# A change to a kernel

A Trainium2 kernel in Tile. Each change is traced through the code before it is run; then its result is given, and at the end why.

## The inputs

From the reference program:

~~~python
D_MODEL = 2048
BATCH = 1
SEQ = 512
DEPTH = 1
HEAD_DIM = 128
D_ATTN = D_MODEL // 2
N_ATTN_HEADS = D_ATTN // HEAD_DIM
D_GMLP = D_MODEL - D_ATTN
N_GMLP_HEADS = D_GMLP // HEAD_DIM
D_MIX = D_ATTN + D_GMLP
CHUNK = 128
Q_BLOCK = 128
D_FF = 4 * D_MODEL
D_IN_PROJ = 3 * D_ATTN + N_ATTN_HEADS + 2 * D_GMLP
EPS = 1e-6
kernel_name = "hymba_fox_gmlp_hybrid_block"
_first_inputs = setup_inputs
_narrow_inputs = setup_inputs
~~~

The reference program's inputs, by name, type and shape:

~~~text
x: float32 [1, 512, 2048]
norm_mix_g: float32 [1, 2048]
w_in: float32 [1, 2048, 5128]
b_f: float32 [1, 8]
gmlp_ln_g: float32 [1, 1024]
gmlp_ln_b: float32 [1, 1024]
w_s: float32 [1, 8, 128, 128]
b_s: float32 [1, 8, 128]
attn_out_g: float32 [1, 1024]
gmlp_out_g: float32 [1, 1024]
w_out: float32 [1, 2048, 2048]
norm_ffn_g: float32 [1, 2048]
w_ff1: float32 [1, 2048, 8192]
w_ff2: float32 [1, 8192, 2048]
norm_final_g: float32 [2048]
~~~

## The kernel

This version passes the check below. Parts that the changes do not touch are left out, as marked.

~~~python
import math
from contextlib import ExitStack
import concourse.bass as bass
from concourse import mybir
from concourse.masks import make_identity
from concourse._compat import with_exitstack
F32 = mybir.dt.float32
F32R = mybir.dt.float32r
BF16 = mybir.dt.bfloat16
AF = mybir.ActivationFunctionType
ALU = mybir.AluOpType
AX = mybir.AxisListType
PE = mybir.EngineType.PE
P = 128
D = 2048
S = 512
NT = S // P
KT = D // P
DA = 1024
H = 8
DFF = 8192
NU = DFF // 512
# ... lines 23 to 26 left out
G_MIX, G_OUT, G_FFN, B_S, B_F, G_LAST = 0, 16, 32, 48, 56, 57
AHEAD = 3
@with_exitstack
def hybrid_block(ctx, tc, xT, win, wf_in, wout, w1, w2, cols_in, ln_in, ws_in, out):
    nc = tc.nc
    const = ctx.enter_context(tc.tile_pool(name="const", bufs=1))
# ... lines 33 to 52 stand in the diff
        return ps_mm.tile([P, 512], F32, tag="mm", name=name)
    def ax(name, which=0):
        return ps_ax.tile([P, 512], F32, tag=f"ax{which}", name=name)
    def f(ap):
        return ap.bitcast(F32)
    warm = t2("warm").bitcast(BF16)[:, 0:512]
    nc.vector.memset(warm, 0.0)
    nc.scalar.copy(sm.tile([P, 1], F32, tag="rs", name="act_warm"), warm[:, 0:1])
# ... lines 61 to 67 left out
    nc.gpsimd.memset(one_col, 1.0)
    mask = const.tile([P, P], F32, name="mask")
    nc.gpsimd.memset(mask, 0.0)
    nc.gpsimd.affine_select(out=mask, in_=mask, pattern=[[-1, P]], compare_op=ALU.is_ge,
                            fill=MASKED, base=0, channel_multiplier=1)
    cols = const.tile([P, 73], F32, name="cols")
# ... lines 74 to 81 stand in the diff
    def load_x(k, n, eng=None):
        (eng or nc.sync).dma_start(out=xr[k // 4][:, k % 4:k % 4 + n, :], in_=xT[k:k + n].rearrange("k p c -> p k c"))
    def split_x(k):
        t = xr[k // 4][:, k % 4, :]
        nc.scalar.copy(xh[k], t)
        nc.vector.tensor_tensor(xl[k], t, f(xh[k]), ALU.subtract)
    def square_x(k):
        t = xr[k // 4][:, k % 4, :]
        if k == 0:
            nc.scalar.activation(ss1, t, AF.Square)
        else:
            nc.scalar.activation(t, t, AF.Square)
            nc.gpsimd.tensor_tensor(ss1, ss1, t, ALU.add)
# ... lines 95 to 102 stand in the diff
        inv_root(r, pr[:, 0:NT], n, NT)
    def spread_parts(r, name):
        dg, dh, dl = t2(f"dg_{name}"), t2(f"dh_{name}", F32R), t2(f"dl_{name}", F32R)
        for tb in range(NT):
            nc.vector.tensor_scalar(dg[:, tb * P:(tb + 1) * P], ident, r[:, tb:tb + 1], None, ALU.mult)
        nc.scalar.copy(dh, dg)
        nc.vector.tensor_tensor(dl, dg, f(dh), ALU.subtract)
        return dh, dl
    def spread(dst, dh, dl, name):
        pb = ax(f"pb_{name}", 1)
# ... lines 113 to 115 left out
    def mm3(ps, ah, al, bh, bl, start, stop):
        nc.tensor.matmul(ps, lhsT=ah, rhs=bh, start=start, stop=False)
        nc.tensor.matmul(ps, lhsT=ah, rhs=bl, start=False, stop=False)
        nc.tensor.matmul(ps, lhsT=al, rhs=bh, start=False, stop=stop)
    def split_w(raw, gcol, name, pool, tags):
        wh = pool.tile([P, 512], F32R, tag=tags[0], name=f"wh_{name}")
        wl = pool.tile([P, 512], F32R, tag=tags[1], name=f"wl_{name}")
        if gcol is None:
            nc.scalar.copy(wh, raw)
            nc.vector.tensor_tensor(wl, raw, f(wh), ALU.subtract)
        else:
            g = cols[:, gcol:gcol + 1]
            nc.scalar.activation(wh, raw, AF.Copy, scale=g)
            nc.vector.scalar_tensor_tensor(wl, raw, g, f(wh), ALU.mult, ALU.subtract)
        return wh, wl
    def load_pair(src, name, parts=1):
        raw = raw_pool.tile([P, 2, 512], F32, tag="raw", name=f"raw_{name}")
        flat = raw.rearrange("p a b -> p (a b)")
        for i in range(parts):
            c = slice(i * 1024 // parts, (i + 1) * 1024 // parts)
# ... lines 136 to 138 left out
    def unit(name, src, piece, nk, gcol, act, feature_major, done, pre=None, split=None, post=None):
        units.append(dict(name=name, src=src, piece=piece, nk=nk, gcol=gcol, act=act,
                          feature_major=feature_major, done=done, pre=pre, split=split,
                          post=post))
    tasks = []
    def start_task(gen, wait=1):
        tasks.append([wait, gen])
    def tick():
        for t in list(tasks):
            t[0] -= 1
            if t[0] <= 0:
                try:
                    t[0] = next(t[1])
                except StopIteration:
                    tasks.remove(t)
    def run_units():
        steps = [(u, k) for u in units for k in range(u["nk"])]
        ready, raws = {}, {}
        def prepare(i):
            u, k = steps[i]
            if u["pre"]:
                u["pre"](k)
            if k % 2 == 0:
                raws[0] = load_pair(u["src"][u["piece"] + k // 2], f"{u['name']}_{k}", 2 if u["pre"] and i == 0 else 1)
            if u["split"]:
                u["split"](k)
            ready[i] = split_w(raws[0][:, k % 2, :], None if u["gcol"] is None else u["gcol"] + k,
                               f"{u['name']}_{k}", w_pool, ("wh", "wl"))
            if u["post"]:
                u["post"](k)
        n = 0
        for i, (u, k) in enumerate(steps):
# ... lines 171 to 175 left out
            wh, wl = ready.pop(i)
            ah, al = u["act"](k)
            for m in range(4):
                c = slice(m * P, (m + 1) * P)
                first, last = k == 0, k == u["nk"] - 1
# ... lines 181 to 188 left out
    def xact(k):
# ... lines 190 to 198 left out
    def v_done(half):
        def done(ps):
            vh, vl = s8(f"vh{half}", F32R), s8(f"vl{half}", F32R)
            for tb in range(NT):
                r = r1[:, tb:tb + 1]
                nc.scalar.activation(vh[:, tb, :], ps[tb], AF.Copy, scale=r)
                nc.vector.scalar_tensor_tensor(vl[:, tb, :], ps[tb], r, f(vh[:, tb, :]), ALU.mult, ALU.subtract)
            v_half[half] = (vh, vl)
            if half == 0:
                gates()
# ... lines 209 to 266 left out
    attn_h, attn_l = [None] * 2, [None] * 2
    def qk_done(u):
        def done(ps):
            qkh, qkl = s8(f"qkh{u}", F32R), s8(f"qkl{u}", F32R)
            for m in range(4):
                t = t2(f"qkt{u}_{m}")
                nc.vector.scalar_tensor_tensor(t, ps[m], 1.0 / math.sqrt(128.0) if m < 2 else 1.0, rB,
                                               ALU.mult, ALU.mult)
                nc.scalar.copy(qkh[:, m, :], t)
                nc.vector.tensor_tensor(qkl[:, m, :], t, f(qkh[:, m, :]), ALU.subtract)
            qk[u] = (qkh, qkl)
            heads.append(2 * u)
            heads.append(2 * u + 1)
# ... lines 280 to 288 left out
    def head_task(h):
# ... lines 290 to 299 left out
        nc.vector.tensor_tensor(nFm.rearrange("p (t c) -> p t c", c=P), pB.rearrange("p (t c) -> p t c", c=P),
                                mask.unsqueeze(1).broadcast_to([P, NT, P]), ALU.add)
        p = {}
        def scores(qb):
            n = (qb + 1) * P
            q = slice(qb * P, n)
            pS = ax(f"pS{h}_{qb}")
            mm3(pS[:, 0:n], qkh[:, i, q], qkl[:, i, q], qkh[:, 2 + i, 0:n], qkl[:, 2 + i, 0:n], True, True)
            p[qb] = t2(f"p{h}_{qb}")
            mx = sm.tile([P, 2], F32, tag="mx", name=f"mx{h}_{qb}")
            m = mx[:, 0:1]
            if qb:
                nc.vector.tensor_tensor_reduce(p[qb][:, 0:qb * P], pS[:, 0:qb * P], nFk[:, 0:qb * P], 1.0, -3.0e38,
                                               ALU.add, ALU.max, accum_out=m)
            nc.vector.tensor_tensor_reduce(p[qb][:, q], pS[:, q], nFm[:, q], 1.0, m if qb else -3.0e38,
                                           ALU.add, ALU.max, accum_out=mx[:, 1:2])
            nFc = nFq[:, qb, h:h + 1]
            nc.vector.tensor_scalar(m, mx[:, 1:2], nFc, None, ALU.subtract)
            nc.vector.tensor_scalar(m, m, -1.0, nFc, ALU.mult, ALU.subtract)
            rs = sm.tile([P, 1], F32, tag="rs", name=f"rs{h}_{qb}")
            nc.scalar.activation(p[qb][:, 0:n], p[qb][:, 0:n], AF.Exp, bias=m, accum_out=rs)
            nc.vector.reciprocal(rs, rs)
            nc.vector.tensor_scalar(p[qb][:, 0:n], p[qb][:, 0:n], rs, None, ALU.mult)
        def transposes(qb):
            q = slice(qb * P, (qb + 1) * P)
            pT = ax(f"pT{h}_{qb}", 1)
            for kb in range(qb + 1):
                nc.tensor.transpose(pT[:, kb * P:(kb + 1) * P], p[qb][:, kb * P:(kb + 1) * P], ident)
            pTv = pT.rearrange("p (k c) -> p k c", c=P)[:, 0:qb + 1, :]
            nc.scalar.copy(pth[:, 0:qb + 1, q], pTv)
            nc.vector.tensor_tensor(ptl[:, 0:qb + 1, q], pTv, f(pth[:, 0:qb + 1, q]), ALU.subtract)
        scores(0)
        yield 1
        scores(1)
# ... lines 334 to 340 stand in the diff
        transposes(1)
        yield 1
        transposes(2)
        yield 1
        transposes(3)
        yield 3
        vh, vl = v_half[h // 4]
        pO = ax(f"pO{h}", 1)
        for kb in range(NT):
            c = slice(kb * P, S)
            mm3(pO[:, c], vh[:, kb, hc], vl[:, kb, hc], pth[:, kb, c], ptl[:, kb, c], kb == 0, kb == NT - 1)
        if h % 4 == 0:
            attnT[h // 4] = s8(f"attnT{h // 4}")
        a = attnT[h // 4][:, h % 4, :]
        nc.scalar.copy(a, pO)
        if h == 0:
            attnT["ss"] = const.tile([P, 512], F32, tag="ssum", name="ssa")
            nc.gpsimd.tensor_tensor(attnT["ss"], a, a, ALU.mult)
        else:
            sq = t2(f"sqa{h}")
            nc.gpsimd.tensor_tensor(sq, a, a, ALU.mult)
            nc.gpsimd.tensor_tensor(attnT["ss"], attnT["ss"], sq, ALU.add)
        if h == H - 1:
            yield 3
            r = sm.tile([P, NT], F32, tag="rt", name="rt_attn")
            sum_inv_root(r, attnT["ss"], DA, "attn")
            parts = spread_parts(r, "attn")
            yield 5
            spread(rA, *parts, "attn")
    def attn_split_task():
        for c in range(2):
            attn_h[c], attn_l[c] = s8(f"ah{c}", F32R), s8(f"al{c}", F32R)
            for j in range(4):
                nc.scalar.copy(attn_h[c][:, j, :], attnT[c][:, j, :])
                nc.vector.tensor_tensor(attn_l[c][:, j, :], attnT[c][:, j, :], f(attn_h[c][:, j, :]), ALU.subtract)
                yield 1
    def gelu_take(ps, dst):
        for tb in range(NT):
            nc.scalar.activation(dst[:, tb, :], ps[tb], AF.Copy, scale=r1[:, tb:tb + 1])
    def gelu_twice(z, name):
        w = t2(f"w{name}")
        nc.scalar.activation(w, z, AF.Square)
        nc.vector.scalar_tensor_tensor(w, w, 1.0 / GELU_B, z, ALU.add, ALU.mult)
        nc.scalar.activation(w, w, AF.Tanh, scale=GELU_C * GELU_B)
        nc.vector.scalar_tensor_tensor(z, w, 1.0, z, ALU.add, ALU.mult)
# ... lines 386 to 390 left out
    def spatial_weight(h):
        ws = sm.tile([P, P], F32, tag="sel", name=f"ws{h}", bufs=2)
        wsh = sm.tile([P, P], F32R, tag="wsh", name=f"wsh{h}", bufs=2)
        wsl = sm.tile([P, P], F32R, tag="wsl", name=f"wsl{h}", bufs=2)
# ... lines 395 to 397 left out
        nc.scalar.copy(wsh, ws)
        nc.vector.tensor_tensor(wsl, ws, f(wsh), ALU.subtract)
        gate_w[h] = wsh, wsl
    def zv_done(c):
        def done(ps):
            gv[c] = s8(f"gv{c}")
            gelu_take(ps, gv[c])
            start_task(zv_task(c))
        return done
    def zv_task(c):
        if c == 0:
            gate_w["ln"] = s8("ln")
            nc.scalar.dma_start(out=gate_w["ln"], in_=ln_in.broadcast_to([P, 4, 512]))
        for tb in range(NT):
            gelu_twice(gv[c][:, tb, :], f"zv{c}_{tb}")
            nc.vector.bn_stats(bn[:, tb, c, :], gv[c][:, tb, :])
            yield 1
# ... lines 415 to 420 left out
        yield 1
        for cc in range(2):
            gvh[cc], gvl[cc] = s8(f"gvh{cc}", F32R), s8(f"gvl{cc}", F32R)
            for tb in range(NT):
                g = gv[cc][:, tb, :]
                nc.vector.scalar_tensor_tensor(g, g, mv[:, tb, 0:1], ln[:, cc, :], ALU.subtract, ALU.mult)
                nc.vector.scalar_tensor_tensor(g, g, rstd[:, tb:tb + 1], ln[:, 2 + cc, :], ALU.mult, ALU.add)
                nc.scalar.copy(gvh[cc][:, tb, :], g)
                nc.vector.tensor_tensor(gvl[cc][:, tb, :], g, f(gvh[cc][:, tb, :]), ALU.subtract)
                yield 1
    ssg = const.tile([P, NT, 2], F32, name="ssg")
    rg = const.tile([P, NT], F32, name="rg")
    rG = const.tile([P, 512], F32, tag="rB", name="rG")
# ... lines 434 to 440 stand in the diff
    def mix_task(c, u):
        def mix(j):
            h = 4 * c + j
            hc = slice(j * P, (j + 1) * P)
            pm = ax(f"pm{h}").rearrange("p (t c) -> p t c", c=P)
            wsh, wsl = gate_w[h]
            mm3(pm, wsh, wsl, gvh[c][:, :, hc], gvl[c][:, :, hc], True, True)
            nc.vector.scalar_tensor_tensor(u[:, :, hc], pm, cols[:, B_S + h:B_S + h + 1], u[:, :, hc],
                                           ALU.add, ALU.mult)
        def turn(j):
            if j == 0:
                gm_h[c], gm_l[c] = s8(f"gh{c}", F32R), s8(f"gl{c}", F32R)
            pg = ax(f"pg{c}_{j}", 1 - j % 2)
            for tb in range(NT):
                nc.tensor.transpose(pg[:, tb * P:(tb + 1) * P], u[:, tb, j * P:(j + 1) * P], ident)
            nc.scalar.copy(gm_h[c][:, j, :], pg)
            nc.vector.tensor_tensor(gm_l[c][:, j, :], pg, f(gm_h[c][:, j, :]), ALU.subtract)
        for tb in range(NT):
            gelu_twice(u[:, tb, :], f"zu{c}_{tb}")
            spatial_weight(4 * c + tb) if tb < 2 else None
            yield 1
        yield 2
        mix(0)
        spatial_weight(4 * c + 2)
        yield 1
        mix(1)
        spatial_weight(4 * c + 3)
        yield 2
        mix(2)
        yield 1
# ... lines 471 to 474 left out
        yield 2
        turn(1)
        yield 1
        turn(2)
        for tb in range(NT):
            nc.scalar.activation(t2(f"sqg{c}_{tb}"), u[:, tb, :], AF.Square, accum_out=ssg[:, tb, c:c + 1])
        if c == 1:
            nc.vector.tensor_reduce(rg, ssg, axis=AX.X, op=ALU.add)
            inv_root(rg, rg, DA, NT, 4.0 * EPS)
            parts = spread_parts(rg, "gm")
        yield 1
        turn(3)
        if c == 1:
            yield 4
            spread(rG, *parts, "gm")
    oa = {}
    ffn = {}
    part = {}
# ... lines 493 to 499 stand in the diff
                nc.vector.tensor_tensor(o, ps[m], rA, ALU.mult)
                nc.gpsimd.tensor_tensor(o, o, f(xh[k]), ALU.add)
                nc.gpsimd.tensor_tensor(o, o, f(xl[k]), ALU.add)
# ... lines 503 to 518 stand in the diff
                else:
# ... lines 520 to 525 stand in the diff
    r2 = const.tile([P, NT], F32, name="r2")
    x2d = [dram.tile([P, NT, 512], F32, name=f"x2d{c}") for c in range(4)]
# ... lines 528 to 534 stand in the diff
            nc.sync.dma_start(out=x2d[c][:, :, m * P:(m + 1) * P], in_=xt.rearrange("p (t c) -> p t c", c=P))
# ... lines 536 to 651 stand in the diff
        def prepare(i):
# ... lines 653 to 671 stand in the diff
        def add_ps(c, op=ALU.add):
            def how(t, ps):
# ... lines 674 to 697 stand in the diff
            a = acc[th, q]
            for t in range(2):
                tb = 2 * th + t
                nc.vector.scalar_tensor_tensor(a[:, t, :], a[:, t, :], r2[:, tb:tb + 1], x2l[:, t, :],
                                               ALU.mult, ALU.add)
                nc.scalar.activation(x2l[:, t, :], a[:, t, :], AF.Square, accum_out=sums[:, tb, q:q + 1])
        def finish(th):
            tbs = slice(2 * th, 2 * th + 2)
            r = rl[:, tbs]
            nc.vector.tensor_reduce(r, sums[:, tbs, :], axis=AX.X, op=ALU.add)
            inv_root(r, r, D, 2)
            for q in range(4):
                for t in range(2):
                    a, rt = acc[th, q][:, t, :], rl[:, 2 * th + t:2 * th + t + 1]
                    if t:
                        nc.scalar.activation(a, a, AF.Copy, scale=rt)
                    else:
# ... lines 715 to 721 stand in the diff
                        for t in range(2):
                            c = 2 * jj + j
                            nc.tensor.transpose(ps[:, j * 256 + t * P:j * 256 + (t + 1) * P],
                                                acc[th, q][:, t, c * P:(c + 1) * P], ident)
                    for j in range(2):
                        k = 4 * q + 2 * jj + j
                        g = cols[:, G_LAST + k:G_LAST + k + 1]
                        d = y[:, 2 * jj + j, :]
                        if j:
                            nc.vector.tensor_scalar(d, ps[:, 256:512], g, None, ALU.mult)
                        else:
                            nc.scalar.activation(d, ps[:, 0:256], AF.Copy, scale=g)
                nc.sync.dma_start(out=out[q * 512:(q + 1) * 512, th * 256:(th + 1) * 256].rearrange("(m p) c -> p m c", p=P),
                                  in_=y)
                if q == 1:
                    yield 1
        banks, kept = {}, {}
        def evacuate(x, p):
            kc, n = units2[x]
            first, end = kc == 0, kc == LAST
            o = order_of(x)
            name = f"{x}_{p}"
            lo, hi = 2 * n, 2 * n + 1
            X, Y, Z = banks["X"], banks.get("Y"), banks.get("Z")
            def done(c):
                if end:
                    settle(*c, x2_for[c])
            if p == P1:
                kept[1], how = keep(f"k1_{x}")
                take(X, how)
                if end:
                    for c in ((0, lo), (0, hi), (1, hi), (1, lo)):
                        x2_for[c] = load_x2(*c)
            elif p == P2:
                add_kept((0, lo), kept[1], first, Y, ALU.add, ALU.add)
                done((0, lo))
            elif p == P6:
                kept[2], how = keep(f"k2_{x}")
                take(X, how)
            elif p == P5:
                kept[5], how = keep(f"k5_{x}")
                take(Z, how)
            elif p == P7:
                add_kept((1, hi), kept[5], first, X, ALU.subtract, ALU.add)
                if o is final:
                    take(X, add_ps((1, lo)))
                done((1, hi))
            elif p == P3:
                add_kept((0, hi), kept[2], first, Z, ALU.add, ALU.subtract)
                done((0, hi))
                if o is final:
                    start_task(finish(0), 1)
            elif p == P4:
                b = banks["W"] if o is final else X
                if first:
                    take(b, lambda t, ps: nc.scalar.copy(acc[1, lo][:, t, :], ps))
                else:
                    take(b, add_ps((1, lo)))
# ... lines 780 to 791 stand in the diff
        n_ready = 3
        for i, (x, p, h) in enumerate(groups):
            while n_ready < len(groups) and n_ready <= i + 2:
# ... lines 795 to 804 stand in the diff
                chain, new = "W", True
            if h == 0 and new:
                banks[chain] = [mm(f"b{chain}{x}_{t}") for t in range(2)]
            wh, wl = ready.pop(i)
            a = facs[kc, p]
            for j in range(2):
                for t in range(2):
                    c = slice(j * 256 + t * P, j * 256 + (t + 1) * P)
                    ah, al = a[:, h, c], a[:, h, 512 + j * 256 + t * P:512 + j * 256 + (t + 1) * P]
                    bh, bl = wh[:, j * 512:(j + 1) * 512], wl[:, j * 512:(j + 1) * 512]
                    start, stop = new and h == 0 and j == 0, h == 1 and j == 1
                    for w, (l, r) in enumerate(((ah, bh), (ah, bl), (al, bh))):
                        nc.tensor.matmul(banks[chain][t], lhsT=l, rhs=r, start=start and w == 0,
                                         stop=stop and w == 2, skip_group_check=True)
            if h == 1:
                evacuate(x, p)
                if n == 1:
                    load_factor(kc + 1, p)
            tick()
        while tasks:
            tick()
    def first_load(k):
# ... lines 827 to 829 left out
        elif k % 2 == 0:
            load_x(k, 2)
    def first_post(k):
# ... lines 833 to 837 left out
        if k == KT - 1:
            start_task(norm1_task(), AHEAD)
    def in_unit(i, name, feature_major, done, *hooks):
        unit(name, win, 8 * i, KT, G_MIX, xact, feature_major, done, *hooks)
# ... lines 842 to 849 left out
    in_unit(8, "zu0", False, zu_done(0))
    in_unit(9, "zu1", False, zu_done(1))
    def a_unit(c):
        unit(f"oa{c}", wout, 8 * c, 8, G_OUT,
             lambda k: (attn_h[k // 4][:, k % 4, :], attn_l[k // 4][:, k % 4, :]), True, a_done(c))
# ... lines 855 to 876 stand in the diff
    return w.reshape(k // 256, 2, P, c // 512, 512).transpose(3, 0, 2, 1, 4).reshape(-1, P, 1024)
def kernel(**inputs):
    import numpy as _np
    import concourse.bacc as _bacc
    import concourse.tile as _tile
# ... lines 882 to 893 left out
    forget = _np.zeros((1, P), a["b_f"].dtype)
    forget[0, 0:H] = forget[0, 32:32 + H] = a["b_f"][0]
    laid = {
        "xT": a["x"][0].T.reshape(KT, P, S),
        "win": _pieces(_np, _np.concatenate(order, axis=1)),
        "wf": w_in[:, 3 * DA:z0].reshape(KT, P, H).transpose(1, 0, 2),
        "wout": _pieces(_np, a["w_out"][0]),
        "w1": _pieces(_np, a["w_ff1"][0]),
        "w2": a["w_ff2"][0].reshape(NU, 2, 2, P, 4, 512).transpose(0, 4, 1, 3, 2, 5).reshape(-1, P, 1024),
        "cols": _np.concatenate([_np.concatenate(columns).reshape(56, P), forget, a["norm_final_g"].reshape(KT, P)]).T,
# ... lines 904 to 917 left out
~~~

## The check

Each version is built for the chip and then run in the instruction-level simulator with its race detector on. The run must end, and the outputs must be finite and agree with the reference within bounds. A version can fail by a data race, a semaphore race, a deadlock, NaN or inf, wrong values, a read of memory that it has not written, or a refusal by the build. The simulator fills memory that was never written with NaN and refuses most reads of bytes that still belong to an earlier tile. Tile gives a tile its slot at its first write; tiles of one tag take their slots in the order in which the code first writes them, while other ready work may be reordered; a deadlock over slots is found when the kernel is built.

## Change 1, to the kernel above

~~~diff
--- before.py
+++ after.py
@@ -33,20 +33,20 @@
     sm = ctx.enter_context(tc.tile_pool(name="sm", bufs=4))
     raw_pool = ctx.enter_context(tc.tile_pool(name="raw_pool", bufs=4))
     dram = ctx.enter_context(tc.tile_pool(name="dram", bufs=1, space=bass.MemoryType.DRAM))
-    early = ExitStack()
-    def early_pool(name, bufs):
-        return early.enter_context(tc.tile_pool(name=name, bufs=bufs, side="right", reuse_waits="tile"))
-    b_pool = ctx.enter_context(tc.tile_pool(name="b_pool", bufs=1))
-    xs_stack = ExitStack()
-    w_pool = xs_stack.enter_context(tc.tile_pool(name="w_pool", bufs=4, reuse_waits="tile"))
-    xs_pool = xs_stack.enter_context(tc.tile_pool(name="xs_pool", bufs=32, reuse_waits="tile"))
-    s8_pool = early_pool("s8_pool", 10)
-    t2_pool = early_pool("t2_pool", 7)
+    left_stack, right_stack = ExitStack(), ExitStack()
+    def pool(name, bufs, side, stack=ctx):
+        return stack.enter_context(tc.tile_pool(name=name, bufs=bufs, side=side, reuse_waits="tile"))
+    w_pool = pool("w_pool", 4, "left")
+    sl_pool = pool("sl_pool", 8, "left", left_stack)
+    sx_pool = pool("sx_pool", 2, "right")
+    b_pool = pool("b_pool", 1, "right", right_stack)
+    t2_pool = pool("t2_pool", 7, "right", right_stack)
+    sr_pool = pool("sr_pool", 8, "right", right_stack)
     ps_mm = ctx.enter_context(tc.tile_pool(name="ps_mm", bufs=6, space=bass.MemoryType.PSUM))
     ps_ax = ctx.enter_context(tc.tile_pool(name="ps_ax", bufs=1, space=bass.MemoryType.PSUM))
     ctx.enter_context(tc.manual_schedule(engines={PE}))
-    def s8(name, dtype=F32):
-        return s8_pool.tile([P, 4, 512], dtype, tag="s8", name=name)
+    def s8(name, dtype=F32, where=None):
+        return (where or sr_pool).tile([P, 4, 512], dtype, tag="s8", name=name)
     def t2(name, dtype=F32):
         return t2_pool.tile([P, 512], dtype, tag="t2", name=name)
     def mm(name):
@@ -74,8 +74,8 @@
     pwarm = ax("pwarm")
     for _ in range(12):
         nc.tensor.matmul(pwarm, lhsT=warm[:, 0:P], rhs=warm, start=True, stop=True)
-    xh = [xs_pool.tile([P, 512], F32R, tag="xs", name=f"xh{k}") for k in range(KT)]
-    xl = [xs_pool.tile([P, 512], F32R, tag="xs", name=f"xl{k}") for k in range(KT)]
+    xh4, xl4 = ([s8(f"{n}{c}", F32R, sl_pool) for c in range(4)] for n in ("xh", "xl"))
+    xh, xl = ([x4[k // 4][:, k % 4, :] for k in range(KT)] for x4 in (xh4, xl4))
     ss1 = const.tile([P, 512], F32, tag="ssum", name="ss1")
     xr = [s8(f"xr{c}") for c in range(4)]
     nc.scalar.dma_start(out=cols, in_=cols_in)
@@ -95,8 +95,8 @@
     def inv_root(dst, src, n, m, eps=EPS):
         nc.vector.tensor_scalar(dst, src, 1.0 / n, eps, ALU.mult, ALU.add)
         nc.gpsimd.tensor_tensor(dst, dst, neg_half[:, 0:1].broadcast_to([P, m]), ALU.pow)
-    def sum_inv_root(r, ss, n, name):
-        pr = ax(f"pr_{name}", 1)
+    def sum_inv_root(r, ss, n, name, bank=None):
+        pr = bank or ax(f"pr_{name}", 1)
         for tb in range(NT):
             nc.tensor.matmul(pr[:, tb:tb + 1], lhsT=ss[:, tb * P:(tb + 1) * P], rhs=one_col,
                              start=True, stop=True)
@@ -334,7 +334,7 @@
         yield 1
         scores(2)
         yield 1
-        pth, ptl = s8(f"pth{h}", F32R), s8(f"ptl{h}", F32R)
+        pth, ptl = s8(f"pth{h}", F32R, sx_pool), s8(f"ptl{h}", F32R, sx_pool)
         transposes(0)
         scores(3)
         yield 1
@@ -434,7 +434,7 @@
     gm_h, gm_l = [None] * 2, [None] * 2
     def zu_done(c):
         def done(ps):
-            u = s8(f"u{c}")
+            u = s8(f"u{c}", F32, sx_pool)
             gelu_take(ps, u)
             start_task(mix_task(c, u))
         return done
@@ -493,7 +493,7 @@
     def a_done(c):
         def done(ps):
             if c != 2:
-                oa[c] = s8(f"oa{c}")
+                oa[c] = s8(f"oa{c}", F32, sx_pool if c < 2 else None)
             for m in range(4):
                 k = 4 * c + m
                 o = part[k] = t2(f"part{k}") if c == 2 else oa[c][:, m, :]
@@ -503,16 +503,16 @@
         return done
     def g_done(c):
         def done(ps):
+            if c == 3:
+                stage["first"] = first_product()
+                next(stage["first"])
             if c == 2:
                 oa[c] = s8(f"oa{c}")
             for m in range(4):
                 k = 4 * c + m
                 o, t = oa[c][:, m, :], t2(f"x2_{k}")
-                g = cols[:, G_FFN + k:G_FFN + k + 1]
                 nc.vector.tensor_tensor(t, ps[m], rG, ALU.mult)
                 nc.vector.tensor_tensor(o, part[k], t, ALU.add)
-                nc.scalar.activation(xh[k], o, AF.Copy, scale=g)
-                nc.vector.scalar_tensor_tensor(xl[k], o, g, f(xh[k]), ALU.mult, ALU.subtract)
                 if k == 0:
                     ffn["ss"] = const.tile([P, 512], F32, tag="ssum", name="ssf")
                     nc.scalar.activation(ffn["ss"], o, AF.Square)
@@ -520,6 +520,14 @@
                     nc.scalar.activation(t, o, AF.Square)
                     nc.gpsimd.tensor_tensor(ffn["ss"], ffn["ss"], t, ALU.add)
             start_task(turn_x2(c), 6)
+            scale_x2(c)
+            if c < 2:
+                make_forms(c, range(NF))
+            elif c == 2:
+                make_forms(c, (A11, A12))
+            else:
+                make_forms(2, (S1, S2, S3, S4, A22))
+                make_forms(3, (A11, A12, S1, S2, S3, S4, A22))
             if c == 3:
                 start_task(norm2_task(), 6)
         return done
@@ -528,7 +536,7 @@
     def turn_x2(c):
         for m in range(4):
             xt = t2(f"x2t{c}_{m}")
-            pt = ax(f"px{c}_{m}", m % 2)
+            pt = mm(f"px{c}_{m}") if c == 3 else ax(f"px{c}_{m}", m % 2)
             for tb in range(NT):
                 nc.tensor.transpose(pt[:, tb * P:(tb + 1) * P], oa[c][:, m, tb * P:(tb + 1) * P], ident)
             nc.scalar.copy(xt, pt)
@@ -536,116 +544,199 @@
             yield 2
     def norm2_task():
         r = sm.tile([P, NT], F32, tag="rt", name="rt_ffn")
-        sum_inv_root(r, ffn["ss"], D, "ffn")
+        sum_inv_root(r, ffn["ss"], D, "ffn", mm("pr_ffn"))
         nc.vector.tensor_tensor(r2, r, r, ALU.mult)
         yield 1
     NF = 7
     A11, A12, A22, S1, S2, S3, S4 = range(NF)
+    P1, P2, P3, P4, P5, P6, P7 = range(1, 8)
+    left = {P1: A11, P2: A12, P3: S4, P4: A22, P5: S1, P6: S2, P7: S3}
+    usual = (P1, P2, P5, P6, P7, P3, P4)
     fac = [dram.tile([NF, P, 1024], F32, name=f"fac{u}") for u in range(NU)]
-    t1d = [dram.tile([2, P, 1024], F32, name=f"t1d{u}") for u in range(NU)]
-    t3d = [dram.tile([2, P, 1024], F32, name=f"t3d{u}") for u in range(NU)]
+    stage = {}
     here = tc.keep_in_program_order
+    def pairs(t):
+        return t.rearrange("p (q c) -> p q c", q=2)
+    t1d = [dram.tile([4, P, 512], F32, name=f"t1d{u}") for u in range(NU)]
+    t3d = [dram.tile([4, P, 512], F32, name=f"t3d{u}") for u in range(NU)]
+    def w1_block(u, j, c, n):
+        return w1[8 * u + 2 * j:8 * u + 2 * j + 2][:, :, c:c + n].rearrange("q p c -> p q c")
     def sums_task():
         for u in range(NU):
-            for n in range(2):
-                for e in range(2):
-                    c = slice(512 * e, 512 * (e + 1))
-                    b11, b12, b22 = (b_pool.tile([P, 512], F32, tag=f"b{i}", name=f"b{u}{n}{e}{i}") for i in range(3))
-                    for b, i in ((b12, 2), (b11, 0), (b22, 3)):
-                        here(nc.sync.dma_start(out=b, in_=w2[8 * u + 4 * n + i][:, c]))
-                    yield 2
-                    here(nc.vector.tensor_tensor(b11, b11, b12, ALU.add))
-                    here(nc.vector.tensor_tensor(b22, b22, b12, ALU.add))
-                    yield 2
-                    here(nc.sync.dma_start(out=t1d[u][n][:, c], in_=b11))
-                    here(nc.sync.dma_start(out=t3d[u][n][:, c], in_=b22))
-                    yield 3
-    mid = {}
-    late = ExitStack()
-    def open_mid():
-        early.close()
-        def pool(name, bufs, stack=ctx):
-            return stack.enter_context(tc.tile_pool(name=name, bufs=bufs, side="right", reuse_waits="tile"))
-        mid["f_lo"] = pool("f_lo", 1)
-        mid["w2"] = pool("w2_pool", 3)
-        mid["stage"] = pool("stage", 1, late)
-    def s8m(name, tag, dtype=F32, bufs=1):
-        return mid["stage"].tile([P, 4, 512], dtype, tag=tag, name=name, bufs=bufs)
-    def f1_done(u):
-        def done(ps):
-            if u == 0:
-                open_mid()
-            if u == NU - 1:
-                xs_stack.close()
-                mid["second"] = second_product()
-                next(mid["second"])
-            sq = s8m(f"sq{u}", "sq")
-            for m in range(4):
-                nc.scalar.activation(sq[:, m, :], ps[m], AF.Relu)
-                nc.scalar.activation(sq[:, m, :], sq[:, m, :], AF.Square)
-            start_task(factors_task(u, sq))
-        return done
-    def factors_task(u, sq):
-        def v(t):
-            return t.rearrange("p (j c) -> p j c", j=2)
-        a11, a21 = sq[:, 0:2, 0:256], sq[:, 0:2, 256:512]
-        a12, a22 = sq[:, 2:4, 0:256], sq[:, 2:4, 256:512]
-        s = s8m(f"s{u}", "s")
-        s1, s2, s3, s4 = (v(s[:, i, :]) for i in range(4))
-        form = [a11, a12, a22, s1, s2, s3, s4]
+            for j in range(4):
+                b11, b12, b22 = (b_pool.tile([P, 512], F32, tag=f"b{i}", name=f"b{u}{j}{i}") for i in range(3))
+                for b, c in ((b12, 256), (b11, 0), (b22, 768)):
+                    here(nc.sync.dma_start(out=pairs(b), in_=w1_block(u, j, c, 256)))
+                yield 2
+                here(nc.vector.tensor_tensor(b11, b11, b12, ALU.add))
+                here(nc.vector.tensor_tensor(b22, b22, b12, ALU.add))
+                yield 1
+                here(nc.sync.dma_start(out=t1d[u][j], in_=b11))
+                here(nc.sync.dma_start(out=t3d[u][j], in_=b22))
+                yield 2
+    forms, x2g = {}, {}
+    def scale_x2(c):
+        xg, sx = s8(f"xg{c}", F32, sx_pool), s8(f"sx{c}", F32, sx_pool)
+        for m in range(4):
+            k = 4 * c + m
+            nc.scalar.activation(xg[:, m, :], oa[c][:, m, :], AF.Copy, scale=cols[:, G_FFN + k:G_FFN + k + 1])
+        xv = xg.rearrange("p (i r) c -> p r i c", r=2)
+        a11, a12, a21, a22 = (xv[:, r, :, t:t + 256] for t in (0, 256) for r in range(2))
+        s1, s2, s3, s4 = (pairs(sx[:, i, :]) for i in range(4))
+        nc.vector.tensor_tensor(s1, a21, a22, ALU.subtract)
+        nc.vector.tensor_tensor(s2, s1, a11, ALU.subtract)
+        nc.vector.tensor_tensor(s3, a11, a21, ALU.subtract)
+        nc.vector.tensor_tensor(s4, a12, s2, ALU.add)
+        x2g[c] = [a11, a12, a22, s1, s2, s3, s4]
+    def make_forms(c, which):
+        for i in which:
+            if c % 2 == 0:
+                forms[i, c // 2] = (sr_pool if c // 2 else sl_pool).tile([P, 4, 2, 256], F32R, tag="s8", name=f"form{i}_{c}")
+            t = forms[i, c // 2][:, 2 * (c % 2):2 * (c % 2) + 2]
+            nc.scalar.copy(t[:, :, 0, :], x2g[c][i])
+            nc.vector.tensor_tensor(t[:, :, 1, :], x2g[c][i], f(t[:, :, 0, :]), ALU.subtract)
+    def first_product():
+        groups = [(u, j, p) for u in range(NU) for j in range(4) for p in usual]
+        blocks, ready, banks = {}, {}, {}
+        def load(u, j):
+            if u >= NU:
+                return
+            b11, t1, t3 = (pairs(t2(f"{n}_{u}{j}")) for n in ("b11", "t1", "t3"))
+            r = raw_pool.tile([P, 2, 512], F32, tag="raw", name=f"r{u}{j}")
+            nc.sync.dma_start(out=b11, in_=w1_block(u, j, 0, 256))
+            nc.sync.dma_start(out=r, in_=w1_block(u, j, 512, 512))
+            nc.sync.dma_start(out=t1, in_=pairs(t1d[u][j]))
+            nc.sync.dma_start(out=t3, in_=pairs(t3d[u][j]))
+            blocks[u, j] = {P1: b11, P2: r[:, :, 0:256], P3: r[:, :, 256:512], P4: t1, P5: t1, P6: t1, P7: t3}
+        def prepare(i):
+            u, j, p = groups[i]
+            b = blocks[u, j]
+            if p == P6:
+                nc.vector.tensor_tensor(b[P6], b[P6], b[P3], ALU.add)
+            if p == P4:
+                nc.vector.tensor_tensor(b[P4], b[P4], b[P2], ALU.add)
+            wh = w_pool.tile([P, 512], F32R, tag="wh", name=f"fh{u}{j}_{p}")
+            wl = w_pool.tile([P, 512], F32R, tag="wl", name=f"fl{u}{j}_{p}")
+            nc.scalar.copy(pairs(wh), b[p])
+            nc.vector.tensor_tensor(pairs(wl), b[p], pairs(f(wh)), ALU.subtract)
+            ready[i] = wh, wl
+            if p == P4:
+                load(*divmod(4 * u + j + 2, 4))
+        sq = {}
+        def square(t):
+            nc.scalar.activation(t, t, AF.Relu)
+            nc.scalar.activation(t, t, AF.Square)
+        def evacuate(u, p):
+            ps = banks[p]
+            if p == P1:
+                sq["a"], sq["b"] = s8(f"sqa{u}_", F32, sx_pool), s8(f"sqb{u}_", F32, sx_pool)
+            a0, a1, a2, a3 = (sq["a"][:, i, :] for i in range(4))
+            b0, b1, b2, b3 = (sq["b"][:, i, :] for i in range(4))
+            add = nc.vector.tensor_tensor
+            if p == P1:
+                nc.scalar.copy(a0, ps)
+            elif p == P2:
+                add(a1, a0, ps, ALU.add)
+                square(a1)
+            elif p == P5:
+                nc.scalar.copy(a2, ps)
+            elif p == P6:
+                add(a3, a0, ps, ALU.add)
+            elif p == P7:
+                add(b0, a3, ps, ALU.add)
+                add(b1, a2, b0, ALU.subtract)
+                square(b1)
+            elif p == P3:
+                add(b2, a2, ps, ALU.add)
+                add(b2, b2, a3, ALU.subtract)
+                square(b2)
+            else:
+                add(b0, b0, ps, ALU.add)
+                square(b0)
+                start_task(factors_task(u, [a1, b2, b1, a0, a3, a2, b3], b0))
+        load(0, 0)
+        load(0, 1)
+        for i in range(3):
+            prepare(i)
+        yield
+        n_ready = 3
+        for i, (u, j, p) in enumerate(groups):
+            while n_ready < len(groups) and n_ready <= i + 3:
+                prepare(n_ready)
+                n_ready += 1
+            if j == 0:
+                banks[p] = ax(f"q{u}_{p}", 0 if p == P3 else 1) if p in (P3, P4) else mm(f"q{u}_{p}")
+            if i == len(groups) - 1:
+                stage["second"] = second_product()
+            wh, wl = ready.pop(i)
+            a = forms[left[p], j // 2]
+            for q in range(2):
+                ah, al = a[:, 2 * (j % 2) + q, 0, :], a[:, 2 * (j % 2) + q, 1, :]
+                for m in range(2):
+                    c = slice(q * 256 + m * P, q * 256 + (m + 1) * P)
+                    d = banks[p][:, m * 256:(m + 1) * 256]
+                    for w, (l, r) in enumerate(((wh, ah), (wl, ah), (wh, al))):
+                        nc.tensor.matmul(d, lhsT=l[:, c], rhs=r, start=j == 0 and q == 0 and m == 0 and w == 0,
+                                         stop=j == 3 and q == 1 and w == 2, skip_group_check=True)
+            if i == len(groups) - 1:
+                next(stage["second"])
+            if j == 3:
+                evacuate(u, p)
+            if i % 2:
+                tick()
+    def factors_task(u, form, a21):
+        a11, a12, a22, s1, s2, s3, s4 = form
         def put(i):
-            t = mid["stage"].tile([P, 2, 512], F32R, tag="fc", name=f"fc{u}_{i}", bufs=3)
-            h, l = v(t[:, 0, :]), v(t[:, 1, :])
-            nc.scalar.copy(h, form[i])
-            nc.vector.tensor_tensor(l, form[i], f(h), ALU.subtract)
+            t = raw_pool.tile([P, 2, 512], F32R, tag="raw", name=f"fc{u}_{i}")
+            nc.scalar.copy(t[:, 0, :], form[i])
+            nc.vector.tensor_tensor(t[:, 1, :], form[i], f(t[:, 0, :]), ALU.subtract)
             nc.sync.dma_start(out=fac[u][i], in_=f(t).rearrange("p a c -> p (a c)"))
-        nc.gpsimd.tensor_tensor(s1, a21, a22, ALU.subtract)
-        nc.gpsimd.tensor_tensor(s3, a11, a21, ALU.subtract)
+        yield 1
+        nc.vector.tensor_tensor(s1, a21, a22, ALU.subtract)
+        nc.vector.tensor_tensor(s3, a11, a21, ALU.subtract)
         for i in (A11, A12):
+            put(i)
             yield 1
+        nc.vector.tensor_tensor(s2, s1, a11, ALU.subtract)
+        nc.vector.tensor_tensor(s4, a12, s2, ALU.add)
+        for i in (A22, S1, S3, S2, S4):
             put(i)
-        nc.gpsimd.tensor_tensor(s2, s1, a11, ALU.subtract)
-        nc.gpsimd.tensor_tensor(s4, a12, s2, ALU.add)
-        for i in (A22, S1, S3, S2, S4):
             yield 1
-            put(i)
     def second_product():
-        def pool(name, bufs):
-            return ctx.enter_context(tc.tile_pool(name=name, bufs=bufs, reuse_waits="tile"))
-        acc_pool = pool("acc_pool", 1)
-        s_pool = pool("s_pool", 3)
-        f_hi = pool("f_hi", 1)
-        raw2 = pool("raw2", 5)
-        f_lo, w2_pool = mid["f_lo"], mid["w2"]
+        left_stack.close()
+        right_stack.close()
+        w2_pool = pool("w2_pool", 3, "left")
+        f_lo = pool("f_lo", 1, "left")
+        raw2a = pool("raw2a", 2, "left")
+        acc_pool = pool("acc_pool", 1, "right")
+        f_hi = pool("f_hi", 1, "right")
+        raw2b = pool("raw2b", 2, "right")
+        y_pool = pool("y_pool", 5, "right")
         acc = {(th, q): acc_pool.tile([P, 2, 512], F32, name=f"acc{th}{q}") for th in range(2) for q in range(4)}
         NK = NU // 2
         LAST = NK - 1
-        P1, P2, P3, P4, P5, P6, P7 = range(1, 8)
-        left = {P1: A11, P2: A12, P3: S4, P4: A22, P5: S1, P6: S2, P7: S3}
-        usual = (P1, P2, P5, P6, P7, P3, P4)
         final = (P1, P2, P5, P6, P3, P7, P4)
         units2 = [(kc, n) for kc in range(NK) for n in range(2)]
         def order_of(x):
             return final if units2[x] == (LAST, 1) else usual
         groups = [(x, p, h) for x in range(len(units2)) for p in order_of(x) for h in range(2)]
         raws, facs, ready = {}, {}, {}
-        B11, B21, B22, T1, T3 = range(5)
-        source = {P1: B11, P2: B21, P3: B22, P4: T1, P5: T1, P6: T1, P7: T3}
-        follows = {P1: (0, T3), P6: (1, B11), P7: (1, B21), P3: (1, T1), P4: (1, B22)}
+        B11, B12, B21, B22 = range(4)
+        source = {P1: B11, P2: B21, P3: B22, P4: B21, P5: B11, P6: B11, P7: B12}
+        follows = {P6: B11, P7: B12, P3: B22, P4: B21}
         def load(x, b, h):
             if x >= len(units2):
                 return
             kc, n = units2[x]
-            u = 2 * kc + h
-            t = (raw2 if b in (T1, B22) else raw_pool).tile([P, 2, 512], F32, tag="raw", name=f"raw{x}_{b}_{h}")
-            piece = {B11: w2[u * 8 + 4 * n], B21: w2[u * 8 + 4 * n + 1], B22: w2[u * 8 + 4 * n + 3],
-                     T1: t1d[u][n], T3: t3d[u][n]}[b]
+            row, col = divmod(b, 2)
+            where = {B21: raw2a, B22: raw2b}.get(b, raw_pool)
+            t = where.tile([P, 2, 512], F32, tag="raw", name=f"raw{x}_{b}_{h}")
             raws[x, b, h] = t.rearrange("p a b -> p (a b)")
-            nc.sync.dma_start(out=raws[x, b, h], in_=piece)
+            nc.sync.dma_start(out=raws[x, b, h], in_=w2[((2 * kc + h) * 4 + 2 * n + col) * 2 + row])
         def load_factor(kc, p):
             if kc >= NK:
                 return
-            t = (f_hi if p in (P3, P4) else f_lo).tile([P, 2, 1024], F32R, tag=f"fac{p}", name=f"fac{kc}_{p}")
+            t = (f_hi if p in (P7, P3, P4) else f_lo).tile([P, 2, 1024], F32R, tag=f"fac{p}", name=f"fac{kc}_{p}")
             for h in range(2):
                 nc.sync.dma_start(out=f(t)[:, h, :], in_=fac[2 * kc + h][left[p]])
             facs[kc, p] = t
@@ -653,19 +744,22 @@
             x, p, h = groups[i]
             def raw(b):
                 return raws[x, b, h]
+            if p == P5:
+                nc.vector.tensor_tensor(raw(B11), raw(B11), raw(B12), ALU.add)
             if p == P6:
-                nc.vector.tensor_tensor(raw(T1), raw(T1), raw(B22), ALU.add)
+                nc.vector.tensor_tensor(raw(B11), raw(B11), raw(B22), ALU.add)
+            if p == P7:
+                nc.vector.tensor_tensor(raw(B12), raw(B12), raw(B22), ALU.add)
             s = raw(source[p])
             wh = w2_pool.tile([P, 1024], F32R, tag="wh", name=f"wh{x}_{p}_{h}")
             wl = w2_pool.tile([P, 1024], F32R, tag="wl", name=f"wl{x}_{p}_{h}")
             nc.scalar.copy(wh, s)
             nc.vector.tensor_tensor(wl, s, f(wh), ALU.subtract)
             if p == P6:
-                nc.vector.tensor_tensor(raw(T1), raw(T1), raw(B21), ALU.add)
+                nc.vector.tensor_tensor(raw(B21), raw(B21), raw(B11), ALU.add)
             ready[i] = wh, wl
             if p in follows:
-                ahead, b = follows[p]
-                load(x + ahead, b, h)
+                load(x + 1, follows[p], h)
         def take(bank, how):
             for t in range(2):
                 how(t, bank[t])
@@ -674,24 +768,24 @@
                 nc.vector.tensor_tensor(acc[c][:, t, :], acc[c][:, t, :], ps, op)
             return how
         def keep(name):
-            s = s_pool.tile([P, 2, 512], F32, tag="s", name=name)
+            s = [w_pool.tile([P, 512], F32, tag=tag, name=f"{name}_{tag}") for tag in ("wh", "wl")]
             def how(t, ps):
-                nc.scalar.copy(s[:, t, :], ps)
+                nc.scalar.copy(s[t], ps)
             return s, how
         def add_kept(c, s, first, bank, ps_op, s_op):
-            if first:
-                for t in range(2):
-                    if ps_op is ALU.subtract:
-                        nc.vector.tensor_tensor(acc[c][:, t, :], s[:, t, :], bank[t], ALU.subtract)
-                    else:
-                        nc.vector.tensor_tensor(acc[c][:, t, :], bank[t], s[:, t, :], s_op)
-            else:
-                take(bank, add_ps(c, ps_op))
-                nc.vector.tensor_tensor(acc[c], acc[c], s, s_op)
+            for t in range(2):
+                a = acc[c][:, t, :]
+                if not first:
+                    nc.vector.tensor_tensor(a, a, bank[t], ps_op)
+                    nc.vector.tensor_tensor(a, a, s[t], s_op)
+                elif ps_op is ALU.subtract:
+                    nc.vector.tensor_tensor(a, s[t], bank[t], ALU.subtract)
+                else:
+                    nc.vector.tensor_tensor(a, bank[t], s[t], s_op)
         sums = const.tile([P, NT, 4], F32, name="sums")
         rl = const.tile([P, NT], F32, name="rl")
         def load_x2(th, q):
-            t = late_pool["y"].tile([P, 2, 512], F32, tag="y", name=f"x2l{th}{q}")
+            t = y_pool.tile([P, 2, 512], F32, tag="y", name=f"x2l{th}{q}")
             nc.sync.dma_start(out=t, in_=x2d[q][:, 2 * th:2 * th + 2, :])
             return t
         def settle(th, q, x2l):
@@ -715,7 +809,7 @@
                         nc.vector.tensor_scalar(a, a, rt, None, ALU.mult)
             yield 3
             for q in range(4):
-                y = late_pool["y"].tile([P, 4, 256], F32, tag="y", name=f"y{th}{q}")
+                y = y_pool.tile([P, 4, 256], F32, tag="y", name=f"y{th}{q}")
                 for jj in range(2):
                     ps = mm(f"pt{th}{q}{jj}")
                     for j in range(2):
@@ -780,12 +874,13 @@
                 done((1, lo))
                 if o is final:
                     start_task(finish(1), 1)
-        x2_for, late_pool = {}, {}
-        for p in usual:
+        x2_for = {}
+        for p, b in ((P1, B11), (P2, B21), (P5, B12), (P6, B22)):
             load_factor(0, p)
-            if p in (P1, P2, P5, P6):
-                for h in range(2):
-                    load(0, {P1: B11, P2: B21, P5: T1, P6: B22}[p], h)
+            for h in range(2):
+                load(0, b, h)
+        for p in (P7, P3, P4):
+            load_factor(0, p)
         for i in range(3):
             prepare(i)
         yield
@@ -795,10 +890,6 @@
                 prepare(n_ready)
                 n_ready += 1
             kc, n = units2[x]
-            if x == 2 and not late_pool:
-                assert not tasks, tasks
-                late.close()
-                late_pool["y"] = ctx.enter_context(tc.tile_pool(name="y_pool", bufs=7, side="right", reuse_waits="tile"))
             chain = {P1: "X", P6: "X", P7: "X", P4: "X", P2: "Y", P5: "Z", P3: "Z"}[p]
             new = p in (P1, P2, P5)
             if p == P4 and order_of(x) is final:
@@ -855,22 +946,16 @@
     def g_unit(c):
         unit(f"og{c}", wout, 8 * c + 4, 8, G_OUT + 8,
              lambda k: (gm_h[k // 4][:, k % 4, :], gm_l[k // 4][:, k % 4, :]), True, g_done(c))
-    a_unit(0)
-    a_unit(1)
-    g_unit(0)
-    g_unit(1)
-    a_unit(2)
-    a_unit(3)
-    g_unit(2)
-    g_unit(3)
-    def f1_unit(u):
-        unit(f"f{u}", w1, 8 * u, KT, None, xact, True, f1_done(u))
-    for u in range(NU):
-        f1_unit(u)
+    for c in range(4):
+        a_unit(c)
+    for c in range(4):
+        g_unit(c)
     start_task(attention_task())
     start_task(sums_task(), 18)
     run_units()
-    for _ in mid["second"]:
+    for _ in stage["first"]:
+        pass
+    for _ in stage["second"]:
         pass
 def _pieces(np, w):
     k, c = w.shape
~~~

### Trace

1. The diff by hunk.
- Pools: `w_pool` (4), `sl_pool` (8) on the left; `sx_pool` (2), `b_pool`, `t2_pool` (7), `sr_pool` (8) on the right. `s8` takes `where`, default `sr_pool`, always tag `s8`.
- `xh4`/`xl4` go into `sl_pool`; `sum_inv_root` gains `bank`.
- `pth`/`ptl`, `u{c}`, and `oa{c}` for c < 2 move to `sx_pool`.
- `g_done`: starts `first_product` at c == 3; adds `scale_x2` and `make_forms`; drops the scaled `xh`/`xl` writes.
- `turn_x2(3)` and the norm take `mm` banks.
- `sums_task` now sums w1 blocks into `t1d`/`t3d` `[4, P, 512]`.
- `first_product` is a new seven-product form; `factors_task` uses `raw_pool`.
- `second_product` closes both stacks, opens new pools, and changes sources, `keep`, `add_kept` and `y_pool`.
- Unit order becomes a0..a3, g0..g3.

2. Space. Is there growth? An `s8` tile is 4*512*4 = 8 KiB per partition. Before: w 16 + xs 64 + s8 80 + t2 14 + b 6 + raw 16 = 196 KiB. After: w 16 + sl 64 + sx 16 + sr 64 + t2 14 + b 6 + raw 16 = 196 KiB. The late phase: w 16, raw 16, w2 24, f_lo 32, raw2a 8, acc 32, f_hi 24, raw2b 8, y 20, sx 16, again 196 KiB. There is no growth.

3. `sums_task` against `load`. Does a load of `t1d[u][j]` get traced before its store? A block takes 2+1+2 = 5 ticks after a start at 18. Taking one tick per step (the call is in left-out lines), ten input units and eight output units give 160 + 64 = 224 steps. Block 0 is stored near tick 21 and first read in `g_done(3)` near 223. Block 63 is stored near 18 + 315 + 3 = 336. `first_product` ticks every second group, so block 63 loads near 224 + 3.5*61, about 437. The stores come first throughout, and the task is over before `right_stack.close()` takes `b_pool` away.

4. `raw_pool` at the end of the first product. `next(stage["second"])` writes four raws (B11 and B12, two halves), filling its 4 slots; then `factors_task(15)` writes `fc` tiles. Can these hold each other? B11 is released by P6's preparation and B12 by P7's, neither of which reads unit 15's factors; `load_factor(0, p)` reads `fac[0]` and `fac[1]`. The `fc` tiles then get slots in order. No cycle.

5. `u{c}` and `oa0`/`oa1` in `sx_pool`. `u0` is written at the end of zu0, `u1` sixteen steps later; `oa0` and `oa1` at the ends of a0 and a1, 8 and 16 steps after zu1. The last printed readers of `u` are `turn(3)`; for c == 1 the printed yields put that about fourteen ticks after its start, plus any yield in lines 471 to 474, which are left out. The margin is narrow, but nothing printed breaks it. After those turns, `sx_pool` holds exactly `oa0` and `oa1`.

6. How long do those two live? `a_done(c)` writes `o = oa[c][:, m, :]` and keeps it as `part[k]`. `g_done(c)` for c < 2 allocates nothing new for `oa` and updates in place: `nc.vector.tensor_tensor(o, part[k], t, ALU.add)`. Then come `start_task(turn_x2(c), 6)`, whose transposes read `oa[c]`, and `scale_x2(c)`, which reads it as well. With the new order a0, a1, a2, a3, g0, both tiles have been written before `g_done(0)` runs.

7. `scale_x2(0)` by hand. `xg, sx = s8(f"xg{c}", F32, sx_pool), s8(f"sx{c}", F32, sx_pool)`. The tag is `s8` and `bufs` is 2. The first write of `xg0` is `nc.scalar.activation(xg[:, m, :], oa[c][:, m, :], AF.Copy, ...)` with c = 0, m = 0. A slot is taken at that write. Slots at that moment: one is `oa0`, the other `oa1`; none is free.

8. Can `oa0` give up its slot? Its accessors include the four activations of `scale_x2(0)`, which write into `xg0`. `oa0` is released only after them, and they cannot start until `xg0` has a slot. So `oa0` cannot supply it.

9. Can `oa1` give up its slot? Its accessors include `g_done(1)`'s update, `turn_x2(1)`, and `scale_x2(1)`, which reads `oa[1]` to write `xg1`. `xg1` has the same tag and stands after `xg0` and `sx0` in the code, and first writes of one tag keep code order. So `oa1` is released only after `xg1` is written, which follows `xg0`. The circle is `xg0` -> a slot of `oa0` or `oa1` -> a read that writes `xg0` or `xg1` -> `xg0`.

10. Could reordering or an alias open it? Reordering other ready work frees neither slot, since every release needs a write into a tile that has no slot. `xg0` does not share storage with `oa0` by name; it is a separate `tile()` call. `where or sr_pool` would fall back only for None, and `sx_pool if c < 2 else None` gives `sx_pool` for both 0 and 1. The wait on `left_stack`/`right_stack` does not help, as `sx_pool` is in `ctx`.

11. Remaining places, briefly. The seven forms of c 0 and 1 need 7 slots in `sl_pool`, where `xh4[0]`, `xl4[0]` and further ones must first be released by `a_done`'s residual adds; with all a units before the g units, those reads are traced earlier. The matmul output slices of 256 fp32 stay inside one bank, and `start` is set only on the first matmul in that bank, which agrees with the Trainium skill's PSUM page on two groups sharing a bank: later columns find their bits clear and overwrite. Operands remain legal: the new GpSimd-free sums read SBUF, and `sub`/`add` on PSUM have one PSUM input.

12. Weighing. The slot circle at `xg0` needs no timing: two slots, two holders, and each holder's release lies behind a write to a tile waiting for those slots. It stands before any question of the first product's values. The forecast is that the build finds a deadlock over `sx_pool` slots; the narrow `u1`/`oa1` margin is a lesser risk of the same kind.

Verdict before the run: it deadlocks (chance of passing: 5 in 100).

### Result

The version deadlocked.

~~~text
DeadlockException: Deadlock detected!
Tile al1_4587 (needed by I-4589, InstTensorTensor from kernel.py::375) is waiting for a slot of tag 's8' of pool 'sr_pool' (bufs=8); all of that tag's slots are held by ah0_4471, ah1_4586, al0_4472, attnT1_2720, gh0_4444, gl0_4445, gvh1_4023, gvl1_4024.
Tile wsh6_4779 (needed by I-4783, InstTensorCopy from kernel.py::398) is waiting for a slot of tag 'wsh' of pool 'sm' (bufs=2); all of that tag's slots are held by wsh4_4623, wsh5_4659.
Tile wh_oa1_0_4755 (needed by I-4757, InstActivation from kernel.py::128) is waiting for a slot of tag 'wh' of pool 'w_pool' (bufs=4); all of that tag's slots are held by wh_oa0_4_4667, wh_oa0_5_4690, wh_oa0_6_4719, wh_oa0_7_4735.
Tile b731_4969 (needed by I-4971, InstDMACopy from kernel.py::569) is waiting for a slot of tag 'b1' of pool 'b_pool' (bufs=1); all of that tag's slots are held by b721_4845.
Tile raw_oa2_0_5001 (needed by I-5002, InstDMACopy from kernel.py::136) is waiting for a slot of tag 'raw' of pool 'raw_pool' (bufs=4); all of that tag's slots are held by raw_oa1_0_4753, raw_oa1_2_4813, raw_oa1_4_4875, raw_oa1_6_4927.
If the tiles on a line above must be live at the same time, raise bufs= for their tag or give some of them another tag.
  line 999, in kernel: with _tile.TileContext(nc) as tc:
~~~

## Trying a fix

The first line names `sr_pool`: its 8 slots hold `ah0`, `ah1`, `al0`, `attnT1`, `gh0`, `gl0`, `gvh1`, `gvl1`, and `al1` is a ninth. `attnT1` goes only after `al1` is written. The matmuls of `oa0` from k = 4 read `al1`, and stand in TensorE's order before those of `mix_task(1)` that free `gvh1` and `gvl1`. The old pool of 10 held these nine and `u1`; the split to `sr_pool` 8 and `sx_pool` 2 gave the spare slot to the wrong pool. The other lines are waits behind it. So `al1` belongs in `sx_pool` beside `u1`. `oa0` then takes `attnT1`'s slot, since it must not wait for `u1`, and `oa1` takes one freed by `xh4[0]` or `xl4[0]`. That also empties `sx_pool` for `xg0` and `sx0`, the fault of steps 7 to 9.

~~~diff
--- before.py
+++ after.py
@@ -370,5 +370,5 @@
     def attn_split_task():
         for c in range(2):
-            attn_h[c], attn_l[c] = s8(f"ah{c}", F32R), s8(f"al{c}", F32R)
+            attn_h[c], attn_l[c] = s8(f"ah{c}", F32R), s8(f"al{c}", F32R, sx_pool if c else None)
             for j in range(4):
                 nc.scalar.copy(attn_h[c][:, j, :], attnT[c][:, j, :])
@@ -494,5 +494,5 @@
         def done(ps):
             if c != 2:
-                oa[c] = s8(f"oa{c}", F32, sx_pool if c < 2 else None)
+                oa[c] = s8(f"oa{c}", F32, sl_pool if c == 1 else None)
             for m in range(4):
                 k = 4 * c + m
~~~

No pool grows. `sr_pool` peaks at 8: three attention splits, four gate splits and `oa0`; later `oa3`, `oa2`, four gate splits and two forms. `sl_pool` holds `oa1` and seven forms, also 8. `al1` leaves `sx_pool` after the `a` units, before `xg0`. The risks are `u0` still held when `u1` comes, which the tile numbers make unlikely, and the tight turn of `oa2` before the last form. A fault in the untested products could also show. Chance of passing: 77 in 100.

The patched version passed the check.

The run confirms that both placements together build and pass in the simulator; it was not run on a chip, and neither line was run alone. The patch cures the fault for the check: no pool grows and no work is reordered by hand. It holds one slot of `sx_pool` for `al1` through the `a` units, and gives `oa1` the spare slot of `sl_pool` beside the seven forms. The place of `mix_task(1)`'s matmuls in TensorE's order depends on where `run_units` calls `tick`, which is in left-out lines; the tile numbers in the message agree with it, as `wsh6`, written after `mix(0)`, has a higher number than `wh_oa1_0`.

## Why change 1 failed

The rule, from the code and the message: tiles of one tag that must live together may not exceed the `bufs` of that tag in their own pool, and a free slot in another pool does not help. The PE order that closes the circle comes from `tc.manual_schedule(engines={PE})`. Before the change one tag in one pool of ten let any of these tiles, `u1` among them, take whichever slot came free.

For `xg0` the same rule holds at a later phase: where the release of every holder of a pool's slots stands behind the write of a tile that waits for one of them, no slot comes free. Before the change `g_done` wrote the scaled values into `xh` and `xl`, which had slots of their own.

On a chip. The build stops while the instructions are being ordered, so no program exists and nothing reaches a chip.

The trace in hindsight. The outcome was reached by a different cause. Steps 7 to 10 decided it with a circle at `xg0` in `sx_pool`; the build reported another one, and no tile of `sx_pool` appears in the message. Step 12 is false in "the build finds a deadlock over `sx_pool` slots": the pool reported is `sr_pool`.

Step 2's bytes recount to 196 KiB, but a byte total does not count the live tiles of each pool, and no step counted those of `sr_pool` in the `a` units. Step 5 rested partly on left-out yields.

The `xg0` circle follows from the printed lines but was not run on its own. The patched version does not have it, since `oa0` and `oa1` no longer take slots of `sx_pool`.

To carry over. When one tile pool is split into smaller ones, count the tiles live together in each new pool at every phase, and check whether each holder's release stands behind work, on any engine, that needs the waiting tile.
